# A change to a kernel

A Trainium2 kernel in raw Bass. Each change is traced through the code before it is run; then its result is given, and at the end why.

## The inputs

From the reference program:

~~~python
D_MODEL = 1024
BATCH = 1
SEQ = 512
DEPTH = 1
N_HEADS = 8
HEAD_DIM = 64
V_DIM = 2 * HEAD_DIM
ROPE_THETA = 10000.0
Q_BLOCK = 128
SSM_GROUP = 16
SSM_GROUPS = 32
SSM_WIDTH = SSM_GROUP * SSM_GROUPS
SSM_STATE = 64
DT_MIN = 0.001
DT_MAX = 0.1
D_FF = 2816
CONV_WIDTH = 3
EPS = 1e-6
QK_COLS = N_HEADS * 2 * HEAD_DIM
V_COLS = N_HEADS * V_DIM
GATE_COLS = 2 * D_MODEL
IN_COLS = 2 * QK_COLS + V_COLS + SSM_WIDTH + GATE_COLS
N_ATTN_HEADS = 8
ATTN_WIDTH = N_ATTN_HEADS * HEAD_DIM
DILATED_PATTERNS = ((128, 1), (512, 4), (2048, 16))
SPAN = 128
MAX_DILATION = 16
PAD_MULT = MAX_DILATION * SPAN
LRU_WIDTH = D_MODEL // 2
N_LRU_BLOCKS = 8
LRU_BLOCK = LRU_WIDTH // N_LRU_BLOCKS
CONV_WIDTH_2 = 4
LRU_C = 8.0
MIX_WIDTH = ATTN_WIDTH + LRU_WIDTH
IN_WIDTH = 3 * ATTN_WIDTH + 2 * LRU_WIDTH
D_FF_2 = 4 * D_MODEL
NORM_EPS = 1e-6
_drawn_inputs = setup_inputs
def setup_inputs(seed=0):
    out = dict(first_inputs(seed))
    for name, value in second_inputs(seed + 1).items():
        if name != "x":
            out[name + "_2"] = value
    return out
def setup_inputs(seed=0):
    import zlib
    import numpy as np
    out = dict(_drawn_inputs(seed))
    spreads = {}
    factors = {'q_norm_gain': 4.401,
     'k_norm_gain': 5.575,
     'lambda_q1': 64.0,
     'subln_gain': 3.762,
     'ssm_a_re': 64.0,
     'ssm_a_im': 32.296,
     'ssm_log_dt': 34.336,
     'ssm_b_re': 45.744,
     'ssm_b_im': 46.008,
     'ssm_c_re': 45.88,
     'ssm_c_im': 45.752,
     'b_glu': 49.986,
     'norm2_gain': 3.644,
     'conv_b': 3.052,
     'b_rgate_2': 64.0,
     'b_igate_2': 64.0,
     'mix_norm_pre_2': 7.285,
     'mix_norm_post_2': 8.0,
     'mlp_norm_pre_2': 8.0,
     'mlp_norm_post_2': 8.0,
     'conv_b_2': 8.0}
    for name, (base, spread) in spreads.items():
        noise = np.random.default_rng([zlib.crc32(name.encode()), seed]).standard_normal(out[name].shape)
        drawn = base * np.exp(spread * noise) if base else spread * noise
        out[name] = __import__('jax').numpy.asarray(drawn.astype(out[name].dtype))
    for name, factor in factors.items():
        out[name] = (out[name] * factor).astype(out[name].dtype)
    return out
~~~

## The kernel

This version passes the check below. Parts that the changes do not touch are left out, as marked.

~~~python
from contextlib import ExitStack
import concourse.bass as bass
from concourse import mybir
P = 128
T = 512
D = 1024
KT = D // P
HEADS = 8
QB = T // P
FF1 = 2816 // P
FF2 = 4096 // P
SSM_T = 512 // P
LANE_T = 2048 // P
PAIRS = 4
LRU_T = 512 // P
CHUNK = 8
STEP = 8
NCH = T // STEP
GRP = 16
EPS = 1e-6
LAM_INIT = 0.8 - 0.6
TWO_PI = 6.283185307179586
RING = 4
BIG = 12582912.0
# ... lines 25 to 27 left out
ALU = mybir.AluOpType
ACT = mybir.ActivationFunctionType
AX = mybir.AxisListType
C_ID, C_ONES, C_BLK, C_ROT, C_MULT, C_EPS, C_EPS64, C_HPI = 0, 128, 256, 384, 512, 1024, 1025, 1026
N_CONST = 1028
M_ID, M_TRI, M_UNI = 0, 128, 256
N_MASK = 256 + 512
PARAMS = {}
# ... lines 36 to 42 left out
N_PARAM = _at
def chunks_of(tiles):
    return [(a, min(a + CHUNK, tiles)) for a in range(0, tiles, CHUNK)]
def ffn_order(tiles):
    n = len(chunks_of(tiles))
    out = [("up", 0)]
    for c in range(1, n):
        out += [("up", c), ("down", c - 1)]
    return out + [("down", n - 1)]
GATES_FIRST, GATES_LAST = (8, 9, 10, 11, 12, 13, 14, 15, 0, 1, 2, 3), (4, 5, 6, 7)
# ... lines 53 to 72 left out
UNITS = unit_order()
UNIT = {name: n for n, name in enumerate(UNITS)}
TILE = {}
TILES_AFTER = []
_o = 0
for _n in UNITS:
# ... lines 79 to 82 left out
    else:
        TILE[_n] = _o
        _o += 1
    TILES_AFTER.append(_o)
SPLIT = {}
_o = 0
# ... lines 89 to 92 left out
GR_AT = [[], [0], [1], [], [2, 3]]
SRC = {}
# ... lines 95 to 101 left out
PI_1, PI_2, PI_3 = 6.28125, 0.0019350051879882812, 3.0199159795074593e-07
def aux_order():
    x, y, s = [("stat", 1), "lam", "kt"], [], []
    for name in ("bt", ("er", 0), ("er", 1), "e", ("y", 0), ("y", 1), "yt"):
        s += [(name, 0), (name, 1)]
    for h in range(HEADS + 2):
        g = h - 1
        if 0 <= g < HEADS:
            x.append(("vt", g))
            s += [("s", g, 0), ("s", g, 1)]
        if h >= 2:
            y.append(("pv", h - 2))
        if 0 <= g < HEADS:
            s += [("t", g, 0), ("t", g, 1)]
        if h < HEADS:
            x.append(("ssq_k", h))
            y.append(("rot_k", h))
        if h >= 2:
            x.append(("ssq_o", h - 2))
        if 0 <= g < HEADS:
            s += [("s", g, 2), ("s", g, 3)]
        if h < HEADS:
            x.append(("ssq_q", h))
            y.append(("rot_q", h))
        if 0 <= g < HEADS:
            s += [("t", g, 2), ("t", g, 3)]
    x += [("stat", 2), ("stat", 3)]
    for t in range(LRU_T):
        x.append(("rg", t))
        y.append(("ig", t))
    for j in range(PAIRS + 1):
        if j > 0:
            for i in (0, 2):
                s += [("p", j - 1, i), ("p", j - 1, i + 1), ("t2", j - 1, i), ("t2", j - 1, i + 1)]
            y.append(("pv2", j - 1))
        if j < PAIRS:
            x.append(("vt2", j))
    x += [("stat", n) for n in (4, 5, 6)]
    return x, y, s
EXPS = {name: n for n, name in enumerate(u for u in aux_order()[2] if u[0] in ("s", "p"))}
XUSE, YUSE, SUSE = ({name: n for n, name in enumerate(names)} for names in aux_order())
def build(nc, weights, x_dram, consts, rope, masks, params, ssm_b, ssm_c, lru_w, out):
    with ExitStack() as ctx:
        def sb(name, shape, dt=F32, scope=ctx):
            return scope.enter_context(nc.sbuf_tensor(name, shape, dt))
        def sem(name):
            return ctx.enter_context(nc.semaphore(name))
# ... lines 149 to 176 left out
                kq_rs = sb("kq_rs", [P, 3, T], scope=s)
# ... lines 178 to 240 left out
        kq_sq = [sqr[:, 0], sqr[:, 1], nrm[:, 0]]
        u_dram = nc.dram_tensor("u_dram", (2 * LANE_T, GRP, STEP, NCH), F32).ap()
        k_dram = nc.dram_tensor("k_dram", (2 * LANE_T, GRP, P), F32).ap()
        def mix(m):
            return gates[:, 8 + m]
        def psum(name, shape):
            return ctx.enter_context(nc.psum_tensor(name, shape, F32))
        pg = [psum(f"pg{b}", [P, T]) for b in range(2)]
        px, py = psum("px", [P, T]), psum("py", [P, T])
# ... lines 250 to 255 left out
        px_full, px_free = sem("px_full"), sem("px_free")
        py_full, py_free = sem("py_full"), sem("py_free")
# ... lines 258 to 279 left out
        ones = cst[:, C_ONES:C_ONES + P]
# ... lines 281 to 284 left out
        def par(name, i=0):
            a, w = PARAMS[name]
            return prm[:, a + i:a + i + 1]
        def pars(name):
            a, w = PARAMS[name]
            return prm[:, a:a + w]
        def cc(i):
            return cst[:, i:i + 1]
        def evacuated(eng, name):
            eng.wait_ge(pg_free[TILE[name] % 2], TILE[name] // 2 + 1)
        def px_read(eng, name):
            eng.wait_ge(px_free, XUSE[name] + 1)
        def py_read(eng, name):
            eng.wait_ge(py_free, YUSE[name] + 1)
        def ps_read(eng, name):
            eng.wait_ge(ps_free[SUSE[name] % 2], SUSE[name] // 2 + 1)
        def ps_ready(eng, name):
            eng.wait_ge(ps_full, SUSE[name] + 1)
            return ps[SUSE[name] % 2]
# ... lines 304 to 308 left out
            def weights_to(u):
                sp.dma_start(w_raw[:, u], weights[u].rearrange("p (k m) -> p k m", k=KT)).then_inc(w_landed[u], 16)
# ... lines 311 to 319 left out
            def next_weights(u):
                sp.wait_ge(lo_in[u % RING], 16 * (u // RING))
                sp.dma_start(w_raw[:, u % RING], weights[u].rearrange("p (k m) -> p k m", k=KT))\
                    .then_inc(w_landed[u % RING], 16)
# ... lines 324 to 357 left out
            def lo(u, s):
                pool.wait_ge(hi_done, u + 1)
                pool.dma_start(w_lo[:, s], w_raw[:, s], accum_op=ALU.add).then_inc(lo_in[s], 16)
# ... lines 361 to 371 left out
        def _(pe):
# ... lines 373 to 388 left out
            def named(name, xh, xl, **kw):
                tile(UNIT[name], TILE[name], xh, xl, **kw)
            def model(t_hi, t_lo):
                return (lambda k: t_hi[:, k]), (lambda k: t_lo[:, k])
            XH, XL = model(x_hi, x_lo)
            def x_use(name):
                if XUSE[name] > 0:
                    pe.wait_ge(px_free, XUSE[name])
            def y_use(name):
                if YUSE[name] > 0:
                    pe.wait_ge(py_free, YUSE[name])
            def s_use(name):
                n = SUSE[name]
                if n >= 2:
                    pe.wait_ge(ps_free[n % 2], n // 2)
                return ps[n % 2]
            def statistic(n):
                x_use(("stat", n))
                pe.wait_ge(sq_read, (KT - 2) * (n if n < 5 else n - 1))
                pe.matmul(px[:], ones, sq_sum[:], start=True, stop=False)
                pe.wait_ge(sq_done, KT * n)
                pe.matmul(px[:], ones, sqr[:, (KT - 1) % 2], start=False, stop=True).then_inc(px_full, 1)
            def stat5(k):
                if k == 0:
                    x_use(("stat", 5))
                pe.wait_ge(sq_done, KT * 4 + k + 1)
                pe.matmul(px[:], ones, sqr[:, k % 2], start=k == 0, stop=k == KT - 1)\
                    .then_inc(px_full if k == KT - 1 else sq5_read, 1)
            pe.wait_ge(c_landed, 16)
            statistic(1)
            x_use("lam")
            pe.wait_ge(lam_dve, 1)
            pe.matmul(px[:, 0:2], ones, lam_t[:, 0:2], start=True, stop=True).then_inc(px_full, 1)
            def input_turns():
                pe.wait_ge(s_landed, 32)
                for r in range(2):
                    bank = s_use(("bt", r))
                    for t in range(SSM_T):
                        last = pe.transpose(bank[:, 0, P * t:P * t + P], b_in[:, t, r, :], ident)
                    last.then_inc(ps_full, 1)
            def flat(bank):
                return bank[:].rearrange("p a t -> p (a t)")
            def into_turns(half):
                for r in range(2):
                    bank = flat(s_use((("er", half), r)))
                    pe.wait_ge(e_made, r + 1)
                    for n in range(LANE_T // 2):
                        last = pe.transpose(bank[:, P * n:P * n + P], e_lane[:, r, LANE_T // 2 * half + n, :], ident)
                    last.then_inc(ps_full, 1)
            def chunk_inputs():
                ps_read(pe, (("er", 1), 0))
                ps_read(pe, (("er", 1), 1))
                pe.wait_ge(u_in, 16 * STEP)
                for r in range(2):
                    bank = flat(s_use(("e", r)))
                    for n in range(LANE_T):
                        for h in range(2):
                            last = pe.matmul(bank[64 * h:64 * h + 64, NCH * n:NCH * n + NCH],
                                             e_sb[:, r, n, 64 * h:64 * h + 64], u_rows[:, 2 * n + h, :], start=True, stop=True)
                    last.then_inc(ps_full, 1)
            def kernels():
                x_use("kt")
                pe.wait_ge(g_made, 1)
                for t in range(SSM_T):
                    for r in range(2):
                        for q in range(4):
                            n = 4 * t + q
                            last = pe.matmul(px[32 * q:32 * q + 32, P * t:P * t + P], b_lane[:, r, 32 * n:32 * n + 32],
                                             gt[:, r, n, 0:STEP, :].rearrange("p d c -> p (d c)"), start=r == 0, stop=r == 1)
                last.then_inc(px_full, 1)
            def chunk_outputs(half):
                banks = [flat(s_use((("y", half), h))) for h in range(2)]
# ... lines 461 to 475 left out
            def output_turns(half):
                bank = s_use(("yt", half))
                ps_read(pe, (("y", half), 0))
                ps_read(pe, (("y", half), 1))
                for t in range(2):
                    for step in range(STEP):
                        last = pe.transpose(bank[:, t, NCH * step:NCH * step + NCH], y_tok[half][:, t, step, :],
                                            ident[0:NCH, 0:NCH])
                last.then_inc(ps_full, 1)
# ... lines 485 to 495 left out
            def scores(h, i):
                bank, w = s_use(("s", h, i)), P * (i + 1)
                pe.wait_ge(roped, 2 * h + 2)
                for c in range(2):
                    r = slice(64 * c, 64 * c + 64)
                    pe.matmul(bank[:, c, 0:w], qq[r, h % 2, P * i:P * i + P], kk[r, h % 2, 0:w], start=True, stop=False)
                for c in range(2):
                    last = pe.matmul(bank[:, c, P * i:w], ident_b, msk[:, M_TRI:M_TRI + P], start=False, stop=True)
                last.then_inc(ps_full, 1)
            def turn(h, i):
                bank = s_use(("t", h, i))
                pe.wait_ge(combed, 4 * h + i + 1)
                for j in range(i + 1):
                    last = pe.transpose(bank[:, 0, P * j:P * j + P], pa[:, i % 2, P * j:P * j + P], ident)
                last.then_inc(ps_full, 1)
            def kq_sums(h, name, n):
                x_use(("ssq_" + name, h))
                evacuated(pe, (name, h))
                pe.matmul(px[:], block_ones, kq_sq[n], start=True, stop=True).then_inc(px_full, 1)
                y_use(("rot_" + name, h))
                pe.matmul(py[:], rotate, kq_raw[:, n], start=True, stop=True).then_inc(py_full, 1)
            def glu(m):
                tile(UNIT[("glu", m // 2)], TILE[("glu", m)], *model(g_hi, g_lo), first_split=SPLIT["g"] if m == 0 else None,
                     ks=range(4), off=4 * (m % 2))
            def ssm(n):
                for m in (2 * n, 2 * n + 1):
                    tile(UNIT[("ssm", n)], TILE[("ssm", m)], *model(s_hi, s_lo),
                         first_split=SPLIT["s"] if m == 0 else None, ks=range(4), off=4 * (m % 2))
            named(("k", 0), XH, XL)
            for m in range(SSM_T):
                glu(m)
            named(("q", 0), XH, XL)
            kq_sums(0, "k", 0)
            for n in range(4):
                ssm(n)
            named(("v", 0), XH, XL)
            kq_sums(0, "q", 1)
            for h in range(1, HEADS + 2):
                g = h - 1
                attends = g < HEADS
                if h < HEADS:
                    named(("k", h), XH, XL)
                if attends:
                    x_use(("vt", g))
                    evacuated(pe, ("v", g))
                    for j in range(QB):
                        last = pe.transpose(px[:, P * j:P * j + P], v_raw[:, P * j:P * j + P], ident)
                    last.then_inc(px_full, 1)
                    scores(g, 0)
                    scores(g, 1)
                if h == HEADS:
                    named(("gate", 4), XH, XL)
                if h == HEADS + 1:
                    named(("gate", 6), XH, XL)
                if h >= 2:
                    y_use(("pv", h - 2))
                    px_read(pe, ("vt", h - 2))
                    ps_read(pe, ("t", h - 2, 2))
                    ps_read(pe, ("t", h - 2, 3))
                    for j in range(QB):
                        last = pe.matmul(py[:, P * j:T], vv[:, h % 2, j, :], pt[:, j, P * j:T],
                                         start=j == 0, stop=j == QB - 1)
                    last.then_inc(py_full, 1)
                if h < HEADS:
                    named(("q", h), XH, XL)
                if h == HEADS + 1:
                    named(("gate", 7), XH, XL)
                if attends:
                    turn(g, 0)
                    turn(g, 1)
                if h < HEADS:
                    kq_sums(h, "k", 0)
                if h >= 2:
                    x_use(("ssq_o", h - 2))
                    pe.wait_ge(o_sq, h - 1)
                    pe.matmul(px[:], ones, kq_sq[2], start=True, stop=True).then_inc(px_full, 1)
                if attends:
                    scores(g, 2)
                    scores(g, 3)
                if h < HEADS:
                    named(("v", h), XH, XL)
                    kq_sums(h, "q", 1)
                if h == HEADS:
                    named(("gate", 5), XH, XL)
                if attends:
                    turn(g, 2)
                    turn(g, 3)
            for m in range(KT):
                named(("attn", m), XH, XL, first_split=SPLIT["o"] if m == 0 else None)
            MH, ML = model(mix_hi, mix_lo)
            for m in range(KT):
                named(("out", m), MH, ML, first_split=SPLIT["mix"] if m == 0 else None)
            statistic(2)
            def ffn(tiles, ups, down, split_in, split_act, hi, lo_, stat_n):
                order = ffn_order(tiles)
                for kind, c in order:
                    a, b = chunks_of(tiles)[c]
                    if kind == "up":
                        for i in range(a, b):
                            for n, up in enumerate(ups):
                                first = i == 0 and n == 0
                                named((up, i), XH, XL, first_split=SPLIT[split_in] if first else None,
                                      ahead_of=stat5 if first and stat_n == 6 else None)
                    else:
                        for m in range(KT):
# ... lines 601 to 604 left out
            def lru_gate(t):
                for c, (bank, use, full, name) in enumerate(((px, x_use, px_full, "rg"), (py, y_use, py_full, "ig"))):
                    use((name, t))
                    if c == 0:
                        pe.wait_ge(xc_done, 3 * t + 3)
                        pe.wait_ge(l_landed, 16)
                    pe.matmul(bank[:], lru_b[:, c, t], xc[:, t], start=True, stop=True).then_inc(full, 1)
            for t in range(LRU_T):
                named(("xr", t), XH, XL, first_split=SPLIT["norm3"] if t == 0 else None)
                if t > 0:
                    lru_gate(t - 1)
            def scores2(j, i):
                bank, w = s_use(("p", j, i)), P * (i + 1)
                for c in range(2):
                    r = slice(64 * c, 64 * c + 64)
                    pe.matmul(bank[:, c, 0:w], qq2[r, j % 2, P * i:P * i + P], kk2[r, j % 2, 0:w], start=True, stop=False)
                for c in range(2):
                    last = pe.matmul(bank[:, c, 0:w], ident_b, msk[:, M_UNI + T - w:M_UNI + T], start=False, stop=True)
                last.then_inc(ps_full, 1)
            def turn2(j, i):
                bank = s_use(("t2", j, i))
                pe.wait_ge(combed, 4 * (HEADS + j) + i + 1)
                for c in range(2):
                    for b in range(i + 1):
                        last = pe.transpose(bank[:, c, P * b:P * b + P], pr2[:, i % 2, c, P * b:P * b + P], ident)
                last.then_inc(ps_full, 1)
            def values2(j, i):
                if i == 0:
                    y_use(("pv2", j))
                ps_read(pe, ("t2", j, i))
                for b in range(i + 1):
                    for c in range(2):
                        r = slice(64 * c, 64 * c + 64)
                        last = pe.matmul(py[r, P * i:P * i + P], vv2[:, b, r], pt2[:, i % 2, c, b, :],
                                         start=b == 0, stop=b == i)
                if i == QB - 1:
                    last.then_inc(py_full, 1)
            for j in range(PAIRS + 1):
                g = j - 1
# ... lines 644 to 676 left out
                if j < PAIRS:
                    x_use(("vt2", j))
                    evacuated(pe, ("v2", j))
                    for b in range(QB):
                        last = pe.transpose(px[:, P * b:P * b + P], v_raw2[:, P * b:P * b + P], ident)
                    last.then_inc(px_full, 1)
            M2H, M2L = model(mx2_hi, mx2_lo)
            def last_pair(k):
                if k >= 4:
                    pe.wait_ge(xlo_done, SPLIT["rec"] + k - 3)
                if k == 3:
                    py_read(pe, ("pv2", PAIRS - 1))
# ... lines 689 to 693 left out
        def _(act):
            sent = {}
            def put(ins, s):
                ins.then_inc(s, 1)
                sent[s.name] = sent.get(s.name, 0) + 1
                return sent[s.name]
            def hi(u):
                if u >= len(UNITS):
                    return
                s = u % RING
                act.wait_ge(w_landed[s], 16 * (u // RING + 1))
                if u >= RING:
                    act.wait_ge(tile_done, TILES_AFTER[u - RING])
                act.activation(w_hi[:, s], w_raw[:, s], ACT.Copy)
                put(act.activation(w_lo[:, s], w_raw[:, s], ACT.Copy, scale=-1.0), hi_done)
            def ahead(name):
                hi(UNIT[name] + RING - 1)
            def done(name):
                act.wait_ge(tile_done, TILE[name] + 1)
                return pg[TILE[name] % 2][:]
            def free(ins, name):
                ins.then_inc(pg_free[TILE[name] % 2], 1)
            def px_ready(name):
                act.wait_ge(px_full, XUSE[name] + 1)
            def py_ready(name):
                act.wait_ge(py_full, YUSE[name] + 1)
            def split_hi(group, k, dst, src):
                act.wait_ge(src_done, SRC[group] + k + 1)
                put(act.activation(dst, src, ACT.Copy), xhi_done)
            def square(n, k, src):
                if k >= 2 and n == 5:
                    act.wait_ge(sq5_read, k - 1)
                elif k >= 2:
                    act.wait_ge(sq_read, (KT - 2) * (n - 1 if n < 5 else n - 2) + max(1, k - 2))
                elif n > 1:
                    act.wait_ge(px_full, XUSE[("stat", n - 1)] + 1)
                put(act.activation(sqr[:, k % 2], src, ACT.Square), sq_done)
            def ln_and_exp():
                act.preload_act_table_set("natural_log_exp_and_others")
            def inverse_root(n, dst, power=-0.5):
                if n > 1:
                    ln_and_exp()
                px_ready(("stat", n))
                act.activation(dst[:], px[:], ACT.Ln, bias=cc(C_EPS), scale=1.0 / D).then_inc(px_free, 1)
                px_read(act, ("stat", n))
                put(act.activation(dst[:], dst[:], ACT.Exp, scale=power), rstd_ready)
# ... lines 740 to 753 left out
            px_ready("lam")
            act.activation(lam_t[:, 2:4], px[:, 0:2], ACT.Exp).then_inc(px_free, 1)
            act.wait_ge(lane_dve, 1)
            put(act.activation(lane[:, L_MAG], lane[:, L_Z], ACT.Exp), lane_act)
# ... lines 758 to 773 left out
            def gate(g):
                ahead(("gate", g))
                free(act.activation(gates[:, g], done(("gate", g)), ACT.Sigmoid), ("gate", g))
            for n, g in enumerate(GATES_FIRST):
                gate(g)
                if n in (2, 3):
                    for r in range(2):
                        use = (("er", n - 2), r)
                        act.activation(e_sb[:, r, LANE_T // 2 * (n - 2):LANE_T // 2 * (n - 1), :].rearrange("p n m -> p (n m)"),
                                       ps_ready(act, use)[:].rearrange("p a t -> p (a t)"), ACT.Copy)\
                            .then_inc(ps_free[SUSE[use] % 2], 1)
                if n == 6:
                    px_ready("kt")
                    act.activation(rstd[:], px[:], ACT.Copy).then_inc(px_free, 1)
                if n == 10:
                    for half in range(2):
                        for h in range(2):
                            use = (("y", half), h)
                            bank = ps_ready(act, use)
                            for t in range(2):
                                ins = act.activation(
                                    y_tok[half][:, t].rearrange("p s (q h c) -> p h q s c", h=2, c=GRP)[:, h],
                                    bank[0:NCH, t, :].rearrange("p (q s c) -> p q s c", s=STEP, c=GRP), ACT.Copy)
                            ins.then_inc(ps_free[SUSE[use] % 2], 1)
                if n == 11:
                    for half in range(2):
                        use = ("yt", half)
                        bank = ps_ready(act, use)
                        for t in range(2):
                            ins = act.activation(y5[:, 2 * half + t].rearrange("p (c s) -> p s c", s=STEP),
                                                 bank[:, t].rearrange("p (s c) -> p s c", c=NCH), ACT.Gelu_apprx_tanh)
                        ins.then_inc(ps_free[SUSE[use] % 2], 1)
            ps_read(act, ("yt", 0))
            ps_read(act, ("yt", 1))
            for t in range(SSM_T):
                put(act.activation(g_hi[:, t], y5[:, t], ACT.Copy), xhi_done)
            act.dma_start(rtab[:], rope).then_inc(r_landed, 16)
            def exps(use, dst, w, i, negmax, sums):
                act.wait_ge(maxed, EXPS[use] + 1)
                bank = ps_ready(act, use)
                for c in range(2):
                    kw = {"accum_out": sums[:, i % 2, 2 + c:3 + c]} if sums is not None else {}
                    ins = act.activation(dst[:, c, 0:w], bank[:, c, 0:w], ACT.Exp, bias=negmax[:, i % 2, c:c + 1], **kw)
                    ins.then_inc(ps_free[SUSE[use] % 2] if c else act_c, 1)
            def exps1(h, i):
                if 4 * h + i >= 2:
                    act.wait_ge(combed, 4 * h + i - 1)
                exps(("s", h, i), pr[:, i % 2], P * (i + 1), i, soft, soft)
            def turned(h, i):
                w = P * (i + 1)
                bank = ps_ready(act, ("t", h, i))
                act.activation(pt[:, 0:i + 1, P * i:w], bank[:, 0, 0:w].rearrange("p (j q) -> p j q", q=P), ACT.Copy)\
                    .then_inc(ps_free[SUSE[("t", h, i)] % 2], 1)
            def kq_out(h, name, n, gain):
                a = done((name, h))
                if h > 0:
                    act.wait_ge(roped, 2 * h - 1 + n)
                act.activation(kq_sq[n], a, ACT.Square)
                free(act.activation(kq_raw[:, n], a, ACT.Copy, scale=par(gain)), (name, h))
            def head_root(use, n, eps, scale, ready):
                px_ready(use)
                act.activation(kq_rs[:, n], px[:], ACT.Ln, bias=cc(eps), scale=scale).then_inc(px_free, 1)
                px_read(act, use)
                put(act.activation(kq_rs[:, n], kq_rs[:, n], ACT.Exp, scale=-0.5), ready)
            def glu(m):
                if m % 2 == 0:
                    ahead(("glu", m // 2))
                a = done(("glu", m))
                free(act.activation(hid[:, m], a, ACT.Sigmoid, bias=par("b_glu", m)), ("glu", m))
            def late_gate(g):
                ahead(("gate", g))
                free(act.activation(gates[:, g], done(("gate", g)), ACT.Copy), ("gate", g))
            ahead(("k", 0))
            kq_out(0, "k", 0, "kg")
            for m in range(SSM_T):
                glu(m)
            ln_and_exp()
            ahead(("q", 0))
            for m in range(SSM_T):
                split_hi("s", m, s_hi[:, m], y5[:, m])
            kq_out(0, "q", 1, "qg")
            head_root(("ssq_k", 0), 0, C_EPS, 1.0 / 64, rs_k)
            for n in range(4):
                ahead(("ssm", n))
            ahead(("v", 0))
            free(act.activation(v_raw[:], done(("v", 0)), ACT.Copy), ("v", 0))
            head_root(("ssq_q", 0), 1, C_EPS64, 1.0, rs_q)
            for h in range(1, HEADS + 2):
                g = h - 1
                attends = g < HEADS
                if h < HEADS:
                    ahead(("k", h))
                    kq_out(h, "k", 0, "kg")
                if attends:
                    px_ready(("vt", g))
                    act.activation(vv[:, g % 2], px[:].rearrange("p (j d) -> p j d", d=P), ACT.Copy).then_inc(px_free, 1)
                    exps1(g, 0)
                    exps1(g, 1)
                if h == HEADS:
                    late_gate(4)
                if h == HEADS + 1:
                    late_gate(6)
                if h >= 2:
                    py_ready(("pv", h - 2))
                    put(act.activation(kq_sq[2], py[:], ACT.Square), o_sq)
                    act.activation(hid[:, h - 2], py[:], ACT.Copy).then_inc(py_free, 1)
                if h < HEADS:
                    ahead(("q", h))
                    kq_out(h, "q", 1, "qg")
                if h == HEADS + 1:
                    late_gate(7)
                if attends:
                    turned(g, 0)
                if h < HEADS:
                    head_root(("ssq_k", h), 0, C_EPS, 1.0 / 64, rs_k)
                if h >= 2:
                    if h >= 3:
                        act.wait_ge(o_done, h - 2)
                    head_root(("ssq_o", h - 2), 2, C_EPS, 1.0 / P, rs_o)
                if attends:
                    exps1(g, 2)
                    exps1(g, 3)
                if h < HEADS:
                    ahead(("v", h))
                    free(act.activation(v_raw[:], done(("v", h)), ACT.Copy), ("v", h))
                    head_root(("ssq_q", h), 1, C_EPS64, 1.0, rs_q)
                if h == HEADS:
                    late_gate(5)
                if attends:
                    turned(g, 2)
            for h in range(HEADS):
                act.wait_ge(o_done, h + 1)
                put(act.activation(x_hi[:, h], hid[:, h], ACT.Copy), xhi_done)
            for g in GATES_LAST:
                evacuated(act, ("gate", g))
                act.activation(gates[:, g], gates[:, g], ACT.Sigmoid).then_inc(gate_done, 1)
            for m in range(KT):
                ahead(("attn", m))
                if m == 2:
                    act.wait_ge(xlo_done, SPLIT["o"] + KT)
                    act.dma_start(hid[:], x_dram).then_inc(x2_landed, 16)
                split_hi("mix", m, mix_hi[:, m], mix(m))
            for m in range(KT):
                ahead(("out", m))
                evacuated(act, ("out", m))
                square(2, m, hid[:, m])
                split_hi("norm2", m, x_hi[:, m], nrm[:, m % 2])
            inverse_root(2, rstd)
            order = ffn_order(FF1)
            for kind, c in order:
                a, b = chunks_of(FF1)[c]
                if kind == "up":
                    if c >= 2:
                        act.wait_ge(tile_done, TILE[("down", c - 2, KT - 1)] + 1)
                    for i in range(a, b):
                        ahead(("fgate", i))
                        evacuated(act, ("fgate", i))
                        if i >= 2:
                            act.wait_ge(src_done, SRC["act"] + i - 1)
                        put(act.activation(cnv[:, i % 2, 0], cu[:, 0], ACT.Identity, bias=par("cb", i),
                                           scale=par("cw", 88 + i)), cnv_act)
                        if i > a:
                            split_hi("act", i - 1, act_hi[:, c % 2, i - 1 - a], hsrc[:, (i - 1) % 2])
                        ahead(("fval", i))
                        evacuated(act, ("fval", i))
                        put(act.activation(cnv[:, i % 2, 1], cu[:, 1], ACT.Identity, bias=par("cb", FF1 + i),
                                           scale=par("cw", 88 + FF1 + i)), cnv_act)
                        act.wait_ge(cnv_done, 2 * i + 1)
                        put(act.activation(cnv[:, i % 2, 0], cnv[:, i % 2, 0], ACT.Silu), silu_done)
# ... lines 943 to 952 left out
            def lru_gate(t):
                px_ready(("rg", t))
                act.activation(ra[:, t], px[:], ACT.Sigmoid, bias=par("b_r", t)).then_inc(px_free, 1)
                py_ready(("ig", t))
                act.activation(ii[:, t], py[:], ACT.Sigmoid, bias=par("b_i", t)).then_inc(py_free, 1)
            for t in range(LRU_T):
                ahead(("xr", t))
# ... lines 960 to 964 left out
            def turned2(j, i):
                w = P * (i + 1)
                bank = ps_ready(act, ("t2", j, i))
                act.activation(pt2[:, i % 2, :, 0:i + 1, :], bank[:, :, 0:w].rearrange("p c (b q) -> p c b q", q=P), ACT.Copy)\
                    .then_inc(ps_free[SUSE[("t2", j, i)] % 2], 1)
            def exps2(j, i):
                n = 4 * j + i
                if n >= 2:
                    ps_ready(act, ("t2", (n - 2) // 4, (n - 2) % 4))
                exps(("p", j, i), pr2[:, i % 2], P * (i + 1), i, soft2, None)
            for j in range(PAIRS + 1):
# ... lines 976 to 1011 left out
                if j < PAIRS:
                    px_ready(("vt2", j))
                    act.activation(vv2[:], px[:].rearrange("p (b d) -> p b d", d=P), ACT.Copy).then_inc(px_free, 1)
            for m in range(KT):
                ahead(("out2", m))
# ... lines 1017 to 1052 left out
        def _(dve):
            sent = {}
            def put(ins, s):
                ins.then_inc(s, 1)
                sent[s.name] = sent.get(s.name, 0) + 1
                dve.wait_ge(s, sent[s.name])
            def link(ins):
                put(ins, dve_c)
            def done(name):
                dve.wait_ge(tile_done, TILE[name] + 1)
                return pg[TILE[name] % 2][:]
            def free(ins, name):
                ins.then_inc(pg_free[TILE[name] % 2], 1)
                evacuated(dve, name)
            def tt_(out_, a, b, op=ALU.mult):
                return dve.tensor_tensor(out_, a, b, op)
            def stt(out_, a, s, b, op0=ALU.mult, op1=ALU.mult):
                return dve.scalar_tensor_tensor(out_, a, s, b, op0, op1)
            def ts(out_, a, s1, op0, s2=None, op1=ALU.bypass):
                return dve.tensor_scalar(out_, a, s1, s2, op0, op1)
            def split_lo(n, dst, src, hi_):
                dve.wait_ge(xhi_done, n + 1)
                put(tt_(dst, src, hi_.bitcast(F32), ALU.subtract), xlo_done)
            def root_ready(n):
                dve.wait_ge(rstd_ready, n)
            def add_squares(n, k):
                if 1 <= k < KT - 1:
                    dve.wait_ge(sq_done, KT * (n - 1) + k + 1)
                    put(tt_(sq_sum[:], sqr[:, 0] if k == 1 else sq_sum[:], sqr[:, k % 2], ALU.add), sq_read)
            def scaled(group, m, gain, last=KT - 1):
                put(ts(nrm[:, m % 2], hid[:, m], par(gain, m), ALU.mult), src_done)
                for k in ([m - 1] if m > 0 else []) + ([m] if m == last else []):
                    split_lo(SPLIT[group] + k, x_lo[:, k], nrm[:, k % 2], x_hi[:, k])
# ... lines 1086 to 1099 left out
            def L(i):
                return lane[:, i]
# ... lines 1102 to 1136 left out
            def times(dst, t0, a, b, c, d, op):
                tt_(dst, a, b)
                link(tt_(t0, c, d))
                return tt_(dst, dst, t0, op)
            def square_of(c, n, qc, qn):
                tt_(L(qc), L(c), L(c))
                tt_(L(L_T3), L(n), L(n))
                link(tt_(L(qn), L(c), L(n)))
                tt_(L(qc), L(qc), L(L_T3), ALU.subtract)
                link(ts(L(qn), L(qn), 2.0, ALU.mult))
# ... lines 1147 to 1152 left out
                def top(i):
                    return pw[:, i, n:n + 1, :].broadcast_to([P, n, LANE_T])
# ... lines 1155 to 1163 left out
            def powers(i, d):
                return pw[:, i, 0:d].rearrange("p d (n o) -> p n d o", o=1).broadcast_to([P, LANE_T, d, GRP])
            def spread(a, d):
                return a.rearrange("p n (o c) -> p n o c", o=1).broadcast_to([P, LANE_T, d, GRP])
            def narrow(wide):
                return wide.rearrange("p r (n h c) -> p r n h c", h=2, c=GRP)
# ... lines 1170 to 1184 left out
            def scalar(i):
                return lane[:, i, :].rearrange("p (n o) -> p n o", o=1).broadcast_to([P, LANE_T, GRP])
# ... lines 1187 to 1217 left out
                def at_n(i):
                    return lane[:, i, :].rearrange("p (t o) -> p t o", o=1).broadcast_to([P, LANE_T, n])
# ... lines 1220 to 1242 left out
            def lanes(bank):
                return bank[:].rearrange("p a t -> p (a t)").rearrange("p (n c) -> p n c", c=NCH)
# ... lines 1245 to 1289 left out
            for m in range(SSM_T):
                split_lo(SPLIT["s"] + m, s_lo[:, m], y5[:, m], s_hi[:, m])
            def maximum(use, w, i, s):
                bank = ps_ready(dve, use)
                put(dve.tensor_reduce(s[:, i % 2, 0:2], bank[:, :, 0:w], AX.X, ALU.max, negate=True), maxed)
            def combine(h, i):
                w, s = P * (i + 1), soft[:, i % 2]
                ps_read(dve, ("s", h, i))
                link(dve.reciprocal(s[:, 4:6], s[:, 2:4]))
                link(ts(s[:, 5:6], s[:, 5:6], lam_t[:, 5:6], ALU.mult))
                link(ts(pr[:, i % 2, 1, 0:w], pr[:, i % 2, 1, 0:w], s[:, 5:6], ALU.mult))
                n = 4 * h + i
                if n >= 2:
                    ps_ready(dve, ("t", (n - 2) // 4, (n - 2) % 4))
                put(stt(pa[:, i % 2, 0:w], pr[:, i % 2, 0, 0:w], s[:, 4:5], pr[:, i % 2, 1, 0:w], ALU.mult, ALU.add), combed)
            def turned(h, i):
                w = P * (i + 1)
                bank = ps_ready(dve, ("t", h, i))
                dve.tensor_copy(pt[:, 0:i + 1, P * i:w], bank[:, 0, 0:w].rearrange("p (j q) -> p j q", q=P))\
                    .then_inc(ps_free[SUSE[("t", h, i)] % 2], 1)
                ps_read(dve, ("t", h, i))
            def rope_step(h, name, n, ready, dst):
                evacuated(dve, (name, h))
                tt_(rope_a[:, 0], kq_raw[:, n], rtab[:, 0])
                dve.wait_ge(py_full, YUSE[("rot_" + name, h)] + 1)
                tt_(rope_a[:, 1], py[:], rtab[:, 1]).then_inc(py_free, 1)
                py_read(dve, ("rot_" + name, h))
                link(tt_(rope_a[:, 0], rope_a[:, 0], rope_a[:, 1], ALU.add))
                dve.wait_ge(ready, h + 1)
                put(tt_(dst[:, h % 2], rope_a[:, 0], kq_rs[:, n]), roped)
            def ssm_out(n):
                for m in (2 * n, 2 * n + 1):
                    free(tt_(mix(m), done(("ssm", m)), gates[:, 8 + m]), ("ssm", m))
            dve.wait_ge(r_landed, 16)
            rope_step(0, "k", 0, rs_k, kk)
            for n in range(4):
                ssm_out(n)
            rope_step(0, "q", 1, rs_q, qq)
            for h in range(1, HEADS + 2):
                g = h - 1
                attends = g < HEADS
                if attends:
                    maximum(("s", g, 0), P, 0, soft)
                    maximum(("s", g, 1), 2 * P, 1, soft)
                    combine(g, 0)
                    combine(g, 1)
                if attends:
                    turned(g, 1)
                if h >= 2:
                    py_read(dve, ("pv", h - 2))
                    dve.wait_ge(rs_o, h - 1)
                    put(stt(hid[:, h - 2], hid[:, h - 2], lam_t[:, 6:7], kq_rs[:, 2]), o_done)
                if attends:
                    maximum(("s", g, 2), 3 * P, 2, soft)
                    maximum(("s", g, 3), 4 * P, 3, soft)
                if h < HEADS:
                    rope_step(h, "k", 0, rs_k, kk)
                if attends:
                    combine(g, 2)
                    combine(g, 3)
                if h < HEADS:
                    rope_step(h, "q", 1, rs_q, qq)
                if attends:
                    turned(g, 3)
            for h in range(HEADS):
                split_lo(SPLIT["o"] + h, x_lo[:, h], hid[:, h], x_hi[:, h])
            for m in range(KT + 1):
                if m < KT:
                    if m in GATES_LAST:
                        dve.wait_ge(gate_done, m - GATES_LAST[0] + 1)
                    free(tt_(nrm[:, m % 2], done(("attn", m)), gates[:, m]), ("attn", m))
                    evacuated(dve, ("attn", m))
                    put(tt_(mix(m), mix(m), nrm[:, m % 2], ALU.add), src_done)
                if m > 0:
                    split_lo(SPLIT["mix"] + m - 1, mix_lo[:, m - 1], mix(m - 1), mix_hi[:, m - 1])
            dve.wait_ge(x2_landed, 16)
            for m in range(KT):
                free(tt_(hid[:, m], hid[:, m], done(("out", m)), ALU.add), ("out", m))
                add_squares(2, m - 1)
                scaled("norm2", m, "norm2")
            root_ready(2)
            def taps(i, n):
                col, t = (i, FF1 + i)[n], cnv[:, i % 2, n]
                dve.wait_ge(cnv_act, 2 * i + n + 1)
                link(stt(t[:, 1:T], cu[:, n, 0:T - 1], par("cw", 44 + col), t[:, 1:T], ALU.mult, ALU.add))
                put(stt(t[:, 2:T], cu[:, n, 0:T - 2], par("cw", col), t[:, 2:T], ALU.mult, ALU.add), cnv_done)
            def product(i):
                dve.wait_ge(silu_done, i + 1)
                put(tt_(hsrc[:, i % 2], cnv[:, i % 2, 0], cnv[:, i % 2, 1]), src_done)
# ... lines 1379 to 1412 left out
            def lru_factor(t):
                dve.wait_ge(la_done, t + 1)
                link(tt_(nrm[:, t % 2], ra[:, t], ra[:, t]))
                put(stt(tt[:, t], nrm[:, t % 2], 1.0, tt[:, t], ALU.add, ALU.mult), tt_dve)
                py_read(dve, ("ig", t))
                link(tt_(ii[:, t], ii[:, t], xc[:, t]))
            def recurrence(t):
                dve.wait_ge(tt_act, t + 1)
                link(tt_(ii[:, t], ii[:, t], tt[:, t]))
                put(dve.tensor_tensor_scan(xc[:, t], ra[:, t], ii[:, t], 0.0, ALU.mult, ALU.add), lru_h)
# ... lines 1423 to 1433 left out
            def combine2(j, i):
                w, s = P * (i + 1), soft2[:, i % 2]
                ps_read(dve, ("p", j, i))
                for c in range(2):
                    link(dve.tensor_tensor_reduce(pr2[:, i % 2, c, 0:w], pr2[:, i % 2, c, 0:w], mult[:, T - w:T], 1.0, 0.0,
                                                  ALU.mult, ALU.add, s[:, 2 + c:3 + c]))
                link(dve.reciprocal(s[:, 4:6], s[:, 2:4]))
                ts(pr2[:, i % 2, 0, 0:w], pr2[:, i % 2, 0, 0:w], s[:, 4:5], ALU.mult)
                put(ts(pr2[:, i % 2, 1, 0:w], pr2[:, i % 2, 1, 0:w], s[:, 5:6], ALU.mult), combed)
            def turned2(j, i):
                w = P * (i + 1)
                bank = ps_ready(dve, ("t2", j, i))
                dve.tensor_copy(pt2[:, i % 2, :, 0:i + 1, :], bank[:, :, 0:w].rearrange("p c (b q) -> p c b q", q=P))\
                    .then_inc(ps_free[SUSE[("t2", j, i)] % 2], 1)
                ps_read(dve, ("t2", j, i))
            def gr_out(t):
                free(tt_(sqr[:, t % 2], done(("gr", t)), rstd[:]), ("gr", t))
            for j in range(1, PAIRS + 1):
# ... lines 1452 to 1481 left out
                if g >= 0:
                    dve.wait_ge(pv2_hi, g + 1)
                    tt_(mx2_lo[:, g], py[:], mx2_hi[:, g].bitcast(F32), ALU.subtract).then_inc(py_free, 1)
                    py_read(dve, ("pv2", g))
            for m in range(KT):
# ... lines 1487 to 1518 left out
    def tiles(w, m):
        return w[:, m * P:(m + 1) * P].reshape(-1, P, P).transpose(1, 0, 2)
# ... lines 1521 to 1541 left out
def _constants():
# ... lines 1543 to 1563 left out
    rope = np.stack([np.tile(np.cos(ang.astype(np.float64)), (4, 1)), np.tile(np.sin(ang.astype(np.float64)), (4, 1))], axis=1)
    return c, m, rope.astype(np.float32)
def _parameters(i):
    import numpy as np
    def cols(a):
        return np.asarray(a).reshape(-1, P).T
    def lanes(a):
        return np.asarray(a).reshape(LANE_T, P).T
# ... lines 1572 to 1574 left out
    parts = {
# ... lines 1576 to 1578 left out
        "qg": cols(np.tile(i["q_norm_gain"][0], 2)), "kg": cols(np.tile(i["k_norm_gain"][0], 2)),
# ... lines 1580 to 1603 left out
def kernel(**inputs):
# ... lines 1605 to 1615 left out
    args = [nc.dram_tensor(n, a.shape, mybir.dt.from_np(a.dtype), kind="ExternalInput").ap() for n, a in arrays.items()]
    args.append(nc.dram_tensor("out", (P, KT, T), F32, kind="ExternalOutput").ap())
# ... lines 1618 to 1621 left out
~~~

## The check

Each version is built for the chip and then run in the instruction-level simulator with its race detector on. The run must end, and the outputs must be finite and agree with the reference within bounds. A version can fail by a data race, a semaphore race, a deadlock, NaN or inf, wrong values, a read of memory that it has not written, or a refusal by the build. The simulator fills memory that was never written with NaN and refuses most reads of bytes that still belong to an earlier tile.

## Change 1, to the kernel above

~~~diff
--- before.py
+++ after.py
@@ -117,7 +117,7 @@
             x.append(("ssq_k", h))
             y.append(("rot_k", h))
         if h >= 2:
-            x.append(("ssq_o", h - 2))
+            y.append(("ssq_o", h - 2))
         if 0 <= g < HEADS:
             s += [("s", g, 2), ("s", g, 3)]
         if h < HEADS:
@@ -535,6 +535,9 @@
                 attends = g < HEADS
                 if h < HEADS:
                     named(("k", h), XH, XL)
+                if h >= 2:
+                    turn(h - 2, 2)
+                    turn(h - 2, 3)
                 if attends:
                     x_use(("vt", g))
                     evacuated(pe, ("v", g))
@@ -566,9 +569,9 @@
                 if h < HEADS:
                     kq_sums(h, "k", 0)
                 if h >= 2:
-                    x_use(("ssq_o", h - 2))
+                    y_use(("ssq_o", h - 2))
                     pe.wait_ge(o_sq, h - 1)
-                    pe.matmul(px[:], ones, kq_sq[2], start=True, stop=True).then_inc(px_full, 1)
+                    pe.matmul(py[:], ones, kq_sq[2], start=True, stop=True).then_inc(py_full, 1)
                 if attends:
                     scores(g, 2)
                     scores(g, 3)
@@ -577,9 +580,6 @@
                     kq_sums(h, "q", 1)
                 if h == HEADS:
                     named(("gate", 5), XH, XL)
-                if attends:
-                    turn(g, 2)
-                    turn(g, 3)
             for m in range(KT):
                 named(("attn", m), XH, XL, first_split=SPLIT["o"] if m == 0 else None)
             MH, ML = model(mix_hi, mix_lo)
@@ -831,9 +831,14 @@
                 act.activation(kq_sq[n], a, ACT.Square)
                 free(act.activation(kq_raw[:, n], a, ACT.Copy, scale=par(gain)), (name, h))
             def head_root(use, n, eps, scale, ready):
-                px_ready(use)
-                act.activation(kq_rs[:, n], px[:], ACT.Ln, bias=cc(eps), scale=scale).then_inc(px_free, 1)
-                px_read(act, use)
+                if use[0] == "ssq_o":
+                    py_ready(use)
+                    act.activation(kq_rs[:, n], py[:], ACT.Ln, bias=cc(eps), scale=scale).then_inc(py_free, 1)
+                    py_read(act, use)
+                else:
+                    px_ready(use)
+                    act.activation(kq_rs[:, n], px[:], ACT.Ln, bias=cc(eps), scale=scale).then_inc(px_free, 1)
+                    px_read(act, use)
                 put(act.activation(kq_rs[:, n], kq_rs[:, n], ACT.Exp, scale=-0.5), ready)
             def glu(m):
                 if m % 2 == 0:
@@ -864,6 +869,8 @@
                 if h < HEADS:
                     ahead(("k", h))
                     kq_out(h, "k", 0, "kg")
+                if h >= 2:
+                    turned(h - 2, 2)
                 if attends:
                     px_ready(("vt", g))
                     act.activation(vv[:, g % 2], px[:].rearrange("p (j d) -> p j d", d=P), ACT.Copy).then_inc(px_free, 1)
@@ -899,8 +906,6 @@
                     head_root(("ssq_q", h), 1, C_EPS64, 1.0, rs_q)
                 if h == HEADS:
                     late_gate(5)
-                if attends:
-                    turned(g, 2)
             for h in range(HEADS):
                 act.wait_ge(o_done, h + 1)
                 put(act.activation(x_hi[:, h], hid[:, h], ACT.Copy), xhi_done)
@@ -1328,6 +1333,8 @@
             for h in range(1, HEADS + 2):
                 g = h - 1
                 attends = g < HEADS
+                if h >= 2:
+                    turned(h - 2, 3)
                 if attends:
                     maximum(("s", g, 0), P, 0, soft)
                     maximum(("s", g, 1), 2 * P, 1, soft)
@@ -1349,8 +1356,6 @@
                     combine(g, 3)
                 if h < HEADS:
                     rope_step(h, "q", 1, rs_q, qq)
-                if attends:
-                    turned(g, 3)
             for h in range(HEADS):
                 split_lo(SPLIT["o"] + h, x_lo[:, h], hid[:, h], x_hi[:, h])
             for m in range(KT + 1):
~~~

### Trace

1. The diff, hunk by hunk.
 - `aux_order`: `("ssq_o", h - 2)` moves from list `x` to list `y`. This renumbers `XUSE` and `YUSE`, hence counts on `px_full`, `px_free`, `py_full`, `py_free`.
 - PE, top of the head loop: `turn(h - 2, 2)` and `turn(h - 2, 3)` are added after `named(("k", h))`. They touch `ps`, `pa`, `combed`, `ps_full`.
 - PE, ssq_o matmul: it uses `y_use`, bank `py` and `py_full`.
 - PE, loop end: `turn(g, 2)` and `turn(g, 3)` are removed.
 - ACT `head_root`: a branch for ssq_o reads `py`, with `py_ready`, `py_free`, `py_read`.
 - ACT loop: `turned(g, 2)` at the end becomes `turned(h - 2, 2)` after `kq_out(h, "k")`. It writes `pt`.
 - DVE loop: `turned(g, 3)` at the end becomes `turned(h - 2, 3)` at the top. It writes `pt`.

2. Numbering of `YUSE`. The list `y` holds, by trips: h=0 gives rot_k0 = 0, rot_q0 = 1; h=1 gives rot_k1 = 2, rot_q1 = 3; h=2 gives pv0 = 4, rot_k2 = 5, ssq_o0 = 6, rot_q2 = 7. At h=8 and h=9 only pv and ssq_o remain. PE issue order at h=2 is pv0, then `kq_sums(2, "k", 0)` (rot_k2), then ssq_o0, then `kq_sums(2, "q", 1)` (rot_q2). The two orders agree. For `x`, h=2 leaves vt1, ssq_k2, ssq_q2, and PE issues vt1, ssq_k2, ssq_q2 in that order. The lists are consistent.

3. Numbering of `SUSE`. The list has t(g,2), t(g,3) last in trip h, followed by s(g+1,0) in the next trip. PE now issues turn(h-2,2), turn(h-2,3), then scores(h-1,0). At h=2: t(0,2), t(0,3), s(1,0), s(1,1). At h=9: t(7,2), t(7,3), with no scores after. Each head has eight uses, so the banks still alternate as before. The order is unchanged.

4. Can the moved turns block? At h=2 PE `turn(0, 2)` waits `combed >= 3`, and DVE issues `combine(0, 2)` in trip h=1. `combine(0, 3)` there waits `ps_ready` of t(0,1), which PE issues in trip h=1. ACT at h=2 runs `kq_out(2, "k")` before `turned(0, 2)`; it needs tile k2, which PE issues before the turns, and `roped >= 3`, which is rope_step(1,"k") in DVE trip 1. DVE's `turned(0, 3)` needs only PE's turn(0,3). These all proceed.

5. Is `pt` overwritten while read, or read before written? pv(h-2) is preceded on PE by `ps_read` of t(h-2,2) and t(h-2,3), so both late blocks have landed. The previous reader of those blocks is pv(h-3). ACT waited `py_ready(("pv", h-3))` and DVE waited `py_read` for it in trip h-1, both before the moved writes. `pa` is also safe: `combine(g, 0)` waits `ps_ready` of t(g-1,2). Both accesses are ordered.

6. `kq_sq[2]` and the new bank. ACT writes `kq_sq[2]`, then PE waits `o_sq >= h-1` before the ssq_o matmul. The next write of it, one trip later, follows ACT's own `py_ready` for ssq_o. The ScalarE read of `py` is legal, and the `[P, T]` fp32 bank is 2 KiB, the same shape as `px`. `kq_rs[:, 2]` is written only after `o_done >= h-2`. No data fault here.

7. Who frees `py` before ssq_o0? The new `y_use(("ssq_o", 0))` executes `pe.wait_ge(py_free, 6)`. The six increments are:
 - rot_k0 and rot_q0, by DVE `rope_step(0, ...)`;
 - rot_k1 and rot_q1, by DVE `rope_step(1, ...)`;
 - pv0, by ACT's copy `act.activation(hid[:, h - 2], py[:], ACT.Copy).then_inc(py_free, 1)`;
 - rot_k2, by DVE `tt_(rope_a[:, 1], py[:], rtab[:, 1]).then_inc(py_free, 1)` inside `rope_step(2, "k", ...)`.
 In the passing code ssq_o waited on `px_free`, whose preceding use ssq_k2 is released by ACT, not by DVE. That dependency on DVE is new.

8. Does DVE reach `rope_step(2, "k")` without ssq_o0? DVE's trip h=2 runs in this order: `turned(0, 3)`; `maximum` for s(1,0) and s(1,1); `combine(1, 0)`, `combine(1, 1)`; `turned(1, 1)`; `py_read(dve, ("pv", 0))`; `dve.wait_ge(rs_o, h - 1)`, that is `rs_o >= 1`; the `stt` on `hid`; the maxima for s(1,2) and s(1,3); only then `rope_step(h, "k", 0, rs_k, kk)`. So the sixth `py_free` sits behind `rs_o >= 1`.

9. Who raises `rs_o` to 1? ACT's `head_root(("ssq_o", 0), 2, C_EPS, 1.0 / P, rs_o)`, through `put(..., ready)`. It first does `py_ready(use)`, which is `act.wait_ge(py_full, YUSE + 1)`, or 7. The `py_full` increments by then are rot_k0, rot_q0, rot_k1, rot_q1, pv0, rot_k2, which makes 6. The seventh is the ssq_o0 matmul itself, `.then_inc(py_full, 1)`, which stands behind the PE wait of step 7. The ring is:
 - PE waits `py_free >= 6`, needing DVE's rope_step(2,"k");
 - DVE waits `rs_o >= 1`, needing ACT's head_root for ssq_o0;
 - ACT waits `py_full >= 7`, needing PE's ssq_o0 matmul.

10. Can another increment break the ring? The other printed `py_free` sites are later: pv1 in trip 3, the `("ig", t)` activations and `tt_(mx2_lo[:, g], py[:], ...)` in the second layer. Each follows the blocked point on its own engine. The scores (1,2) and (1,3) come after ssq_o on PE, so nothing later on PE runs ahead. The bodies `tile` and `chunk_outputs` are left out, but the order of the three waits is wholly in printed lines.

11. Does anything fail before h=2? At h=1 there is no ssq_o and no turn at the top, since both are under `if h >= 2`. Omitting turns at the end of h=1 leaves `combine(0, 3)` dependent only on t(0,1), as in step 4. DVE trip 1 reaches `rope_step(1, "k")` without an `rs_o` wait. In trip 2 the engines get through vt1, scores(1,0), scores(1,1), pv0, turn(1,0), turn(1,1) and kq_sums(2,"k"), then stop at the ring.

12. Weighing. The buffer moves of `pt`, `pa` and the bank sequence all close. The transfer of ssq_o to `py` places it behind rot_k2, whose reader on DVE stands behind the result of ssq_o. This holds on every schedule, because each engine meets its waits in program order. No earlier race or bad value was found. The forecast is a hang in the second trip of the head loop, with PE, ACT and DVE waiting on each other.

Verdict before the run: it deadlocks (chance of passing: 2 in 100).

### Result

The version deadlocked.

~~~text
DeadlockException: Deadlock detected!
simulate(): machine quiescent with 8 timeline(s) still parked — deadlock:
  Core 0: ACT waits for PE, PE waits for ACT.
  The program has branches, so an instruction said to be still to come may never run.
  Core 0: ACT is stuck at I-8203 (Activation, kernel.py:836): py_full (Sem114) is 6 and must be >= 7. PE I-1862 (Matmult, kernel.py:574) would add 1, but comes 1 instruction after I-1861, where PE is stuck; 33 more instructions would add to it.
  Core 0: PE is stuck at I-1861 (EventSemaphore, just before kernel.py:574): py_free (Sem115) is 5 and must be >= 6. ACT I-8203 (Activation, kernel.py:836) would add 1, but ACT is stuck at it; 34 more instructions would add to it.
  Core 0: SP is stuck at I-12889 (FusedRegOps, just before kernel.py:348): lo_in1 (Sem106) is 128 and must be >= 144. PL I-252 (DMACopy, kernel.py:360) would add 16, but PL is stuck at it; 48 more instructions would add to it.
  Core 0: DVE is stuck at I-10698 (TensorScalarPtr, kernel.py:1075): rs_o (Sem163) is 0 and must be >= 1. ACT I-8205 (Activation, kernel.py:842) would add 1, but comes 1 instruction after I-8203, where ACT is stuck; 7 more instructions would add to it.
  Core 0: PL is stuck at I-252 (DMACopy, kernel.py:360): hi_done (Sem104) is 33 and must be >= 34. ACT I-8219 (Activation, kernel.py:708) would add 1, but comes 10 instructions after I-8203, where ACT is stuck; 192 more instructions would add to it.
~~~

## Trying a fix

Steps 7 to 9 found this ring: PE I-1861 sees `py_free` 5 of 6, ACT `py_full` 6 of 7, DVE `rs_o` 0 of 1. The missing sixth `py_free` is DVE's rot_k2 release, so `rope_step(h, "k", ...)` must precede the `rs_o` wait.

~~~diff
--- before.py
+++ after.py
@@ -1343,4 +1343,6 @@
                 if attends:
                     turned(g, 1)
+                if h < HEADS:
+                    rope_step(h, "k", 0, rs_k, kk)
                 if h >= 2:
                     py_read(dve, ("pv", h - 2))
@@ -1350,6 +1352,4 @@
                     maximum(("s", g, 2), 3 * P, 2, soft)
                     maximum(("s", g, 3), 4 * P, 3, soft)
-                if h < HEADS:
-                    rope_step(h, "k", 0, rs_k, kk)
                 if attends:
                     combine(g, 2)
~~~

The moved step needs rot_k, ssq_k and `rs_k`; PE and ACT produce all three before their ssq_o work, so DVE can free `py`. `roped` keeps its order, and `kk` is still written after the old scores. The later `py_read` of pv may meet ssq_o's increment, but that is ordered after the counted ones. Trips 8 and 9 have no rot_k. A race hidden behind the hang is the remaining risk, judged small. Chance of passing: 90 in 100.

The patched version passed the check.

The run confirms that the moved `rope_step` removes the hang; the patched version was not run on a chip. It cures the fault and keeps the whole change. It gives up the old DVE order: the `stt` and the maxima for s(g,2) and s(g,3) now wait behind the rope and its `rs_k`. "must precede" is too strong: issuing ssq_o before rot_k, in list `y` and on PE, would likely do too.

## Why change 1 failed

A second ring lies in the same lines: the maxima for s(1,2) and s(1,3) also preceded `rope_step` on DVE, while PE issues those scores after ssq_o. The place before both the `rs_o` wait and the maxima therefore breaks both rings; no run showed the second one alone.

The rule comes from the code: each engine meets its waits in program order, so no wait may need an increment that can come only after that same wait has been met. Before the change, ssq_o followed a use of `px` that ACT releases, without DVE's rope.

A chip would hang too (not run); the Trainium skill on debugging hangs lists unsatisfiable semaphore waits as a cause.

The trace in hindsight. Steps 7 to 9 decided it, and the message confirms their values.

Step 10 is false in "The other printed `py_free` sites are later: pv1 in trip 3, the `("ig", t)` activations" and `mx2_lo`: it omits ssq_o's own Ln in `head_root`, which the message names as ACT I-8203. That site sits at the blocked point, so the ring stands. Step 8 lists the maxima before `rope_step` without drawing the second ring through scores(1,2).

The patched version keeps the moved turns and ssq_o on `py`, which supports steps 2 to 6 in the simulator. Nothing decisive rested on left-out lines.

To carry over. When a use moves to another shared PSUM bank, or to any buffer whose uses take turns by counted semaphores, find which engine releases the preceding use of it, and check that this release does not stand behind the moved use's own result or behind work the producer issues after it.
